# A change to a kernel

A Trainium2 kernel in raw Bass. Each change is traced through the code before it is run; then its result is given, and at the end why.

## The inputs

From the reference program:

~~~python
D_MODEL = 1024
BATCH = 1
SEQ = 256
DEPTH = 1
CHUNK = 64
M_HEADS = 4
M_HEAD_DIM = D_MODEL // M_HEADS
M_WIDTH = M_HEADS * M_HEAD_DIM
CONV_K = 4
SGU_BLOCK = 128
SGU_GROUPS = 4
SGU_WIDTH = D_MODEL
SGU_GROUP_DIM = SGU_WIDTH // SGU_GROUPS
D_FF = 2816
PROJ_SIZES = (M_WIDTH, M_WIDTH, M_WIDTH, M_WIDTH, M_HEADS, M_HEADS, 2 * SGU_WIDTH, D_MODEL, D_MODEL)
N_PROJ = 4 * M_WIDTH + 2 * M_HEADS + 2 * SGU_WIDTH + 2 * D_MODEL
RMS_EPS = 1e-6
LN_EPS = 1e-5
DEPTH_2 = 2
N_EVEN = (DEPTH_2 + 1) // 2
N_ODD = DEPTH_2 // 2
N_SUB = 3
FFN_RES = 0.5
D_FF_2 = ((8 * D_MODEL // 3 + 127) // 128) * 128
POOL_WINDOWS = (2, 4, 8, 16)
POOL_GROUPS = len(POOL_WINDOWS)
POOL_DIM = D_MODEL // 2
POOL_GROUP_DIM = POOL_DIM // POOL_GROUPS
D_SSM = D_MODEL
SSD_HEADDIM = 64
SSD_HEADS = D_SSM // SSD_HEADDIM
SSD_GROUPS = 2
D_STATE = 128
CONV_DIM = D_SSM + 2 * SSD_GROUPS * D_STATE
SSD_CHUNK = 128
IN_AB = POOL_DIM + D_SSM + CONV_DIM + SSD_HEADS
OUT_AB = POOL_DIM + D_SSM
def setup_inputs(seed=0):
    out = dict(first_inputs(seed))
    for name, value in second_inputs(seed + 1).items():
        if name != "x":
            out[name + "_2"] = value
    return out
def setup_inputs(seed=0):
    import zlib
    import numpy as np
    out = dict(_drawn_inputs(seed))
    spreads = {}
    factors = {'mlstm_conv_b': 8.0,
     'mlstm_b_igate': 8.0,
     'mlstm_head_norm_g': 4.352,
     'sgu_norm_g': 4.095,
     'sgu_norm_b': 8.0,
     'ffn2_norm_g': 3.075,
     'pool_scale_2': 7.122,
     'ssd_conv_b_2': 8.0,
     'ssd_d_2': 8.0,
     'ssd_norm_g_2': 4.354,
     'mla_q_norm_g_2': 8.0,
     'mla_kv_norm_g_2': 8.0}
    for name, (base, spread) in spreads.items():
        noise = np.random.default_rng([zlib.crc32(name.encode()), seed]).standard_normal(out[name].shape)
        drawn = base * np.exp(spread * noise) if base else spread * noise
        out[name] = __import__('jax').numpy.asarray(drawn.astype(out[name].dtype))
    for name, factor in factors.items():
        out[name] = (out[name] * factor).astype(out[name].dtype)
    return out
~~~

## The kernel

This version passes the check below. Parts that the changes do not touch are left out, as marked.

~~~python
import numpy as np
import concourse.bass as bass
from concourse import mybir
from contextlib import ExitStack
P = 128
T = 256
W = T + 2
D = 1024
KD = D // P
DFF = 2816
STEPS = DFF // 256
BLK = 2048
SLOTS = 3
HEADS_M, DH_M = 4, 256
SGU_G = 4
SSD_H, SSD_P = 16, 64
MLA_H, NOPE, ROPE = 16, 64, 32
DQ = NOPE + ROPE
NEG = -1.0e30
RMS_EPS, LN_EPS = 1e-6, 1e-5
FFN_BLOCKS = 3 * STEPS
MIX1_IN, MIX1_OUT = 32, 4
MIX2_IN, MIX2_OUT = 12, 6
MIX3_IN, MIX3_UQ, MIX3_UKV, MIX3_OUT = 4, 8, 2, 4
PHASES = [("ffn", 0, FFN_BLOCKS), ("mix1", 0, MIX1_IN + MIX1_OUT), ("ffn", 1, FFN_BLOCKS), ("final", 0, 0),
# ... lines 26 to 32 stand in the diff
PARAMS = [("g_ffn1", 8), ("g_mix", 8), ("g_ffn2", 8), ("g_final", 8), ("conv_w1", 64), ("conv_b1", 16),
          ("b_i", 1), ("b_f", 1), ("head_g", 8), ("sgu_bs", 128), ("mod_b", 144), ("norm_g2", 48),
          ("pool_scale", 4), ("conv_w2", 48), ("conv_b2", 12), ("dt_bias", 1), ("a_log", 1), ("ssd_d", 8),
          ("ssd_g", 8), ("q_g", 6), ("kv_g", 2), ("g_final2", 8), ("c", 8), ("w_if", 512), ("w_dt", 128),
          ("w_krope", 768), ("pool_w", 512), ("sgu_wT", 512)]
CONSTS = [("ident", 128), ("maskT", 128), ("ones", 128), ("rope_perm", 96), ("inv_freq", 1),
          ("pool_fix", 64), ("row_of3", 16)]
def offsets(table):
    at, o = {}, 0
    for name, width in table:
        at[name] = (o, o + width)
        o += width
    return at, o
def build_program(nc, a_x, a_pos, a_stream, a_mod, a_params, a_consts, a_sgu, a_out, phases=PHASES):
    F32, F32R, I32 = mybir.dt.float32, mybir.dt.float32r, mybir.dt.int32
    ALU, ACT, AX = mybir.AluOpType, mybir.ActivationFunctionType, mybir.AxisListType
    ds = bass.ds
    P_AT, P_N = offsets(PARAMS)
    C_AT, C_N = offsets(CONSTS)
    first_block, b0 = [], 0
    for _, _, nb in phases:
        first_block.append(b0)
        b0 += nb
    N_BLOCKS = b0
    N_GROUPS = sum(MOD_GROUPS[i] for kind, i, _ in phases if kind == "ffn")
    with ExitStack() as ctx:
        def sb(name, shape, dt=F32):
            return ctx.enter_context(nc.sbuf_tensor(name, shape, dt))
        sems = {}
        def sem(name):
            if name not in sems:
                sems[name] = ctx.enter_context(nc.semaphore(name))
            return sems[name]
        raw = sb("raw", [P, SLOTS, BLK])
        whi = sb("whi", [P, SLOTS, BLK], F32R)
        wlo = sb("wlo", [P, SLOTS, BLK], F32R)
        mod_raw = sb("mod_raw", [P, 2, BLK])
        mod_acc = sb("mod_acc", [P, D])
        mod_tab = sb("mod_tab", [P, 144])
        fold = sb("fold", [P, 32])
        ident_b = sb("ident_b", [P, P], mybir.dt.bfloat16)
        mask_b = sb("mask_b", [P, P], mybir.dt.bfloat16)
        row_parts = sb("row_parts", [96, T], mybir.dt.bfloat16)
        row_of3 = sb("row_of3", [96, 16], mybir.dt.bfloat16)
        c_act = sb("c_act", [P, KD])
        x = sb("x", [P, KD, T])
        xm_wide = sb("xm", [P, KD, W])
        xm = xm_wide[:, :, 0:T]
        sum_cols = sb("sum_cols", [P, KD, 2])
        gmod = sb("gmod", [P, KD])
        gres = sb("gres", [P, KD])
        xh = sb("xh", [P, KD, T], F32R)
        xl = sb("xl", [P, KD, T], F32R)
        std = sb("std", [P, T])
        rstd = sb("rstd", [P, T])
        params = sb("params", [P, P_N])
        consts = sb("consts", [P, C_N])
        cos96 = sb("cos96", [P, T])
        sin96 = sb("sin96", [P, T])
        perm4 = sb("perm4", [P, P])
        rows = sb("rows", [P, 5, T])
        rstats = sb("rstats", [P, 2, 12])
        cols = sb("cols", [P, 72])
        def region(**tensors):
            with ExitStack() as here:
                return [here.enter_context(nc.sbuf_tensor(name, shape, dt)) for name, (shape, dt) in tensors.items()]
        gate, hid, hid_hi, hid_lo, mod_turned, mod_part = region(
            gate=([P, 2, T], F32), hid=([P, 2, T], F32), hid_hi=([P, 2, 2, T], F32R), hid_lo=([P, 2, 2, T], F32R),
            mod_turned=([P, 32, 32], F32), mod_part=([P, 5, 32], F32))
        bank = [ctx.enter_context(nc.psum_tensor(f"bank{i}", [P, 512], F32)) for i in range(8)]
        ACC = bank[0:4]
        GATE, UP, STAT, MODP = bank[4:8]
        def pair(b):
            return b[:, :].rearrange("p (m t) -> p m t", m=2)
        def prm(name):
            lo, hi = P_AT[name]
            return params[:, lo:hi]
        def cst(name):
            lo, hi = C_AT[name]
            return consts[:, lo:hi]
# ... lines 113 to 115 left out
        def use_of(n0, i=0, per=0):
            return n0 // SLOTS + (per // SLOTS) * i
        def act_split(act, n0, i=0, per=0):
            if n0 >= N_BLOCKS:
                return
            s = slot_of(n0)
            act.wait_ge(sem(f"w_loaded{s}"), 16 * use_of(n0, i, per) + 16)
            if n0 >= SLOTS:
                act.wait_ge(sem("w_used"), n0 - SLOTS + 1 + per * i)
            act.activation(whi[:, s, :], raw[:, s, :], ACT.Copy).then_inc(sem("w_hi_ready"), 1)
        def dve_split(dve, n0, i=0, per=0):
            if n0 >= N_BLOCKS:
                return
            s = slot_of(n0)
            dve.wait_ge(sem("w_hi_ready"), n0 + 1 + per * i)
            dve.tensor_tensor(wlo[:, s, :], raw[:, s, :], whi[:, s, :].bitcast(F32), ALU.subtract)\
               .then_inc(sem("w_lo_ready"), 1)
# ... lines 133 to 169 left out
        def pe_in(pe, n0, out, i=0, per=0, first_pass_waits=None, beside=None):
            s = slot_of(n0)
            pe.wait_ge(sem("w_lo_ready"), n0 + 1 + per * i)
            if first_pass_waits is not None:
                for part in range(2):
                    for k in range(KD):
                        pe.wait_ge(sem(("xn_rounded", "xn_split")[part]), first_pass_waits + k + 1)
                        for m in range(2):
                            c = k * 256 + m * P
                            for w in ((whi, wlo) if part == 0 else (whi,)):
                                last = pe.matmul(out[:, m, :], w[:, s, c:c + P], (xh, xl)[part][:, k, :],
                                                 start=(part == 0 and k == 0 and m == 0 and w is whi),
                                                 stop=(part == 1 and k == KD - 1), skip_group_check=True)
                last.then_inc(sem("w_used"), 1)
                return
            for m in range(2):
                for k in range(KD):
                    for j, (wp, ap) in enumerate(PASSES):
                        last = pe.matmul(out[:, m, :], (whi, wlo)[wp][:, s, k * 256 + m * P:k * 256 + m * P + P],
# ... lines 189 to 191 left out
            last.then_inc(sem("w_used"), 1)
# ... lines 193 to 196 left out
        def pe_tok(pe, n0, out):
            s = slot_of(n0)
            pe.wait_ge(sem("w_lo_ready"), n0 + 1)
            for tt in range(2):
                for k in range(KD):
                    for j, (wp, ap) in enumerate(PASSES):
                        last = pe.matmul(out[:, tt, :], (xh, xl)[ap][:, k, tt * P:tt * P + P],
                                         (whi, wlo)[wp][:, s, k * 256:k * 256 + 256],
                                         start=(k == 0 and j == 0), stop=(k == KD - 1 and j == 2))
            last.then_inc(sem("w_used"), 1)
        def pe_out(pe, n0, hi, lo, first, last_block, i=0, per=0, acc=ACC, banks_free=None, between=None, beside=None):
            s = slot_of(n0)
            pe.wait_ge(sem("w_lo_ready"), n0 + 1 + per * i)
            for d in range(KD):
# ... lines 211 to 214 left out
                for kt in range(2):
                    for j, (wp, ap) in enumerate(PASSES):
                        c = kt * D + d * P
                        mm = pe.matmul(pair(acc[d // 2])[:, d % 2, :], (whi, wlo)[wp][:, s, c:c + P],
                                       (hi, lo)[ap][:, kt, :], start=(first and d % 2 == 0 and kt == 0 and j == 0),
                                       stop=(last_block and kt == 1 and j == 2), skip_group_check=True)
                if last_block and d + 1 in [hi for _, hi in X_TILES[:-1]]:
# ... lines 222 to 227 left out
        def dve_residual(dve, n, r, last, scale=None, gain=None, acc=ACC):
            dve_split_half(dve, next_stage(n), 0)
            for b, (k0, k1) in enumerate(X_TILES):
                if b < X_STEPS - 1:
                    dve.wait_ge(sem("acc_ready"), (X_STEPS - 1) * r + b + 1)
                else:
                    dve.wait_ge(sem("w_used"), last + 1)
# ... lines 235 to 392 left out
                split_index[n] = len(split_index)
        residual_index = split_index
        def mod_col(layer, j):
            c = (9 * layer + j) * KD
            return mod_tab[:, c:c + KD]
        MOD_OF = {4: (0, 0), 5: (0, 3), 6: (0, 6), 7: (1, 0), 8: (1, 3), 9: (1, 6)}
        GAIN_OF = {0: "g_ffn1", 1: "g_mix", 2: "g_ffn2", 3: "g_final", 10: "g_final2"}
        def dve_gain(dve, n):
            if n in MOD_OF:
                layer, j = MOD_OF[n]
                g = prm("norm_g2")[:, (3 * layer + j // 3) * KD:(3 * layer + j // 3 + 1) * KD]
                ins = dve.scalar_tensor_tensor(out=gmod[:, :], in0=mod_col(layer, j + 1), scalar=1.0, in1=g,
                                               op0=ALU.add, op1=ALU.mult)
                if n == AFTER_FINAL:
                    dve.memset(sum_cols[:, :, 0:1], 1.0).then_inc(sem("sum_cols_ready"), 1)
                    dve.tensor_tensor(sum_cols[:, :, 1], prm("g_final"), prm("g_final"), ALU.mult).then_inc(sem("sum_cols_ready"), 1)
                    ins.then_inc(sem("gmod_ready"), 1)
                    dve.wait_ge(sem("gmod_ready"), 1)
                    ins = dve.tensor_tensor(gmod[:, :], gmod[:, :], prm("g_final"), ALU.mult)
                ins.then_inc(sem("gmod_ready"), 1)
        def dve_phase_norm(dve, n):
            if n in MOD_OF:
                layer, j = MOD_OF[n]
                dve.wait_ge(sem("gmod_ready"), 2 + sum(m < n for m in MOD_OF))
                dve_norm(dve, n, gmod, mod_col(layer, j))
            else:
                dve_norm(dve, n, prm(GAIN_OF[n]), None, split=(n != 10))
        def dve_phase_residual(dve, n):
            last = first_block[n] + phases[n][2] - 1
            acc = ACC if phases[n][0] == "ffn" else MIX_ACC
            if n in MOD_OF:
                dve.wait_ge(sem("gres_ready"), 1 + sum(m < n for m in MOD_OF))
                dve_residual(dve, n, residual_index[n], last, gain=gres, acc=acc)
            else:
                dve_residual(dve, n, residual_index[n], last, acc=acc, scale=0.5 if n != 1 else 1.0)
        def pe_ffn(pe, n, f, groups):
            F0, S0 = first_block[n], STEPS * f
            pe_norm(pe, n)
            if S0:
                pe.wait_ge(sem("silu_done"), S0)
                pe.wait_ge(sem("hid_ready"), S0)
            pe_in(pe, F0, pair(GATE), first_pass_waits=8 * split_index[n])
            pe_apart(pe, STAT[:, 0:P])
            pe_in(pe, F0 + 1, pair(UP))
            def step(q, i, apart):
                b = F0 + 2 + 3 * q
                pe.wait_ge(sem("silu_done"), S0 + 1 + q + 2 * i)
                pe_in(pe, b, pair(GATE), i, 6)
                if apart:
                    pe_apart(pe, STAT[:, 0:P])
                pe.wait_ge(sem("hid_ready"), S0 + 1 + q + 2 * i)
                pe_in(pe, b + 1, pair(UP), i, 6)
                pe.wait_ge(sem("hid_split"), S0 + 1 + q + 2 * i)
                return b + 2
            def mod_fold():
                pe.wait_ge(sem("mod_summed"), group0[f] + groups)
                pe.wait_ge(sem("fold_ready"), 1)
                if n == AFTER_FINAL:
                    pe.wait_ge(sem("x_updated"), X_STEPS * n)
                for r in range(4):
                    parts = mod_part[:, 0:groups, :].rearrange("p g (j r) -> p r g j", r=4)[:, r]
                    mm = pe.matmul(MODP[32 * r:32 * r + 32, 0:8 * groups].rearrange("p (g j) -> p g j", j=8), fold[:, :], parts,
                                   start=True, stop=True, skip_group_check=True)
                mm.then_inc(sem("mod_reduced"), 1)
            def turn(i, first):
                for q in range(2):
                    b = step(q, i, not first and q == 0)
                    pe_out(pe, b, hid_hi[:, q], hid_lo[:, q], first and q == 0, False, i, 6)
            turn(0, True)
            with pe.Fori(1, 5) as i:
                turn(i, False)
            pe.wait_ge(sem("hid_split"), S0 + STEPS)
            pe_out(pe, F0 + 32, hid_hi[:, 0], hid_lo[:, 0], False, True, between=mod_fold if groups else None)
        def act_ffn(act, n, f, groups):
            F0, S0 = first_block[n], STEPS * f
            act_norm(act, n, shift=mod_col(MOD_OF[n][0], MOD_OF[n][1]) if n in MOD_OF else None)
            if n == TABLES_AT:
                act.dma_start(pos_i[:, :], a_pos).then_inc(sem("pos_loaded"), 16)
            if n == 0:
                act_split(act, 1)
# ... lines 473 to 494 stand in the diff
            dve_phase_norm(dve, n)
            if n == 0:
# ... lines 497 to 510 stand in the diff
                   .then_inc(sem("hid_split"), 1)
            def mod_block(q, g0, i):
                s = q % 2
                dve.wait_ge(sem(f"mod_loaded{s}"), 16 * (2 * g0 + q // 2 + 1) + 32 * i)
                for t in range(2):
                    k = 2 * q + t
                    if k == 0:
                        ins = dve.tensor_scalar(mod_acc[:, :], mod_raw[:, s, 0:D], c_act[:, 0:1], None, ALU.mult)
                    else:
                        dve.wait_ge(sem("mod_step"), 8 * g0 + k + 8 * i)
                        ins = dve.scalar_tensor_tensor(out=mod_acc[:, :], in0=mod_raw[:, s, t * D:t * D + D],
                                                       scalar=c_act[:, k:k + 1], in1=mod_acc[:, :],
                                                       op0=ALU.mult, op1=ALU.add)
                    ins.then_inc(sem("mod_step"), 1)
            def mod_sum(g0, i):
                dve.wait_ge(sem("mod_step"), 8 * g0 + 8 + 8 * i)
                dve.transpose(mod_turned[:, :, :].rearrange("p b c -> p (b c)"), mod_acc[:, :])\
                   .then_inc(sem("mod_transposed"), 1)
                dve.wait_ge(sem("mod_transposed"), g0 + 1 + i)
                dve.tensor_reduce(mod_part[:, ds(i, 1), :].rearrange("p g b -> p (g b)"), mod_turned[:, :, :], AX.X, ALU.add)\
                   .then_inc(sem("mod_summed"), 1)
            def mod_store():
                c0, c1 = 8 * group0[f], 8 * (group0[f] + groups)
                dve.wait_ge(sem("mod_reduced"), 1 + sum(MOD_GROUPS[e] > 0 for e in range(f)))
                dve.tensor_tensor(mod_tab[:, c0:c1], MODP[:, 0:8 * groups], prm("mod_b")[:, c0:c1], ALU.add)\
                   .then_inc(sem("mod_stored"), 1)
            post(F0 + 1, S0, 0)
            def turns(lo, hi, with_mod):
                g0 = group0[f]
# ... lines 540 to 546 stand in the diff
                        if with_mod:
# ... lines 548 to 560 stand in the diff
                dve.wait_ge(sem("mod_stored"), 1 + sum(MOD_GROUPS[e] > 0 for e in range(f)))
        group0, g = {}, 0
        for f in range(6):
            group0[f] = g
            g += MOD_GROUPS[f]
        MIX_ACC = (STAT, MODP, GATE, UP)
        def over(ap, shape):
            return ap.unsqueeze(1).to_broadcast(shape)
        def row_pick(n_rows, r):
            return ident[0:n_rows, r:r + 1].to_broadcast([n_rows, P])
        def act_conv(act, name, src, dst, w, b, t0):
            for m in range(2):
                act.activation(dst[:, m, :], src[:, m, :], ACT.Identity, scale=w[:, 4 * (t0 + m) + 3:4 * (t0 + m) + 4],
                               bias=b[:, t0 + m:t0 + m + 1]).then_inc(sem(name + "_start"), 1)
        def dve_conv(dve, name, src, dst, w, t0, done):
            step = 0
            for s in range(1, 4):
                for m in range(2):
                    wcol = w[:, 4 * (t0 + m) + 3 - s:4 * (t0 + m) + 4 - s]
                    if s == 1 and m == 0:
                        dve.wait_ge(sem(name + "_start"), t0 + 2)
                    elif s > 1:
                        dve.wait_ge(sem(name), done + step - 1)
                    dve.scalar_tensor_tensor(out=dst[:, m, s:T], in0=src[:, m, 0:T - s], scalar=wcol,
                                             in1=dst[:, m, s:T], op0=ALU.mult, op1=ALU.add).then_inc(sem(name), 1)
                    step += 1
        def dve_row_parts(dve, name, src, n, width=T):
            step = sem(name)
            for i, p0 in enumerate((0, 32, 64)):
                part, rest = row_parts[p0:p0 + n, 0:width], src if i == 0 else std[p0:p0 + n, 0:width]
                dve.tensor_copy(part, rest).then_inc(step, 1)
                if i < 2:
                    dve.wait_ge(step, 2 * i + 1)
                    dve.tensor_tensor(std[p0 + 32:p0 + 32 + n, 0:width], rest, part, ALU.subtract).then_inc(step, 1)
                    dve.wait_ge(step, 2 * i + 2)
        def pe_row(pe, out, h, c0, c1, start):
            return pe.matmul(out, row_of3[:, h:h + 1].to_broadcast([96, P]), row_parts[:, c0:c1], start=start, stop=True,
                             skip_group_check=True)
        def pe_mask(pe, out, which):
            lhsT, rhs = (ident_b, mask_b) if which == "maskT" else (mask_b, ident_b)
            return pe.matmul(out, lhsT[:, :], rhs[:, :], start=False, stop=True, skip_group_check=True)
        (qk, v_tok, fo, gsu, sgu_v, pre, e1, p1) = region(
            m1_qk=([P, 16, T], F32), m1_v=([P, 2, D], F32), m1_fo=([P, KD, T], F32), m1_gsu=([P, KD, T], F32),
            m1_sgu_v=([P, 2, D], F32), m1_pre=([P, 2, 2, T], F32), m1_e=([P, 2, 384], F32), m1_p=([P, 2, 384], F32))
        sgu_gb = gsu
        _, merged_hi, _, merged_lo = region(
            m1_over_q=([P, KD, T], F32), m1_merged_hi=([P, KD, T], F32R), m1_over_v=([P, 2, D], F32),
            m1_merged_lo=([P, KD, T], F32R))
        HEAD_A = {12: 0, 14: 1, 16: 2, 18: 3}
        HEAD_B = {13: 0, 15: 1, 17: 2, 19: 3}
        ROWS_AFTER, CCOLS_AFTER, MEAN_AFTER, VAR_AFTER, SPREAD_AFTER, SGU_AFTER = 8, 10, 20, 22, 23, 27
        def pe_mix1(pe, n, _):
            F0 = first_block[n]
            pe_norm(pe, n)
            def blk(j, **kw):
                if 2 <= j < 10:
                    pe.wait_ge(sem("m1_conv"), 6 * (j - 1))
                elif j >= 10:
                    pe.wait_ge(sem("m1_evac"), j - 9)
                out = pair((GATE, UP)[j % 2])
                (pe_tok if 8 <= j < 16 else pe_in)(pe, F0 + j, out, **kw)
            def gates():
                for k in range(KD):
                    mm = pe.matmul(MODP[0:64, 0:T], prm("w_if")[:, k * 64:k * 64 + 64], xm[:, k, :],
                                   start=(k == 0), stop=(k == KD - 1))
                mm.then_inc(sem("m1_gates"), 1)
            def ccols():
                pe.wait_ge(sem("m1_row"), 13)
                for tt in range(2):
                    mm = pe.matmul(STAT[:, 4 * tt:4 * tt + 4], rows[0:4, 0, tt * P:tt * P + P], ident[0:4, 0:4],
                                   start=True, stop=True)
                mm.then_inc(sem("m1_ccols"), 1)
            def head_a(h):
                if h >= 1:
                    pe.wait_ge(sem("m1_p"), h)
                else:
                    pe.wait_ge(sem("m1_silu"), 8)
                for st in range(2):
                    for k in range(2):
                        mm = pe.matmul(ACC[0][:, 256 * st:256 * st + T - P * st], qk[:, 8 + 2 * h + k, st * P:st * P + P],
# ... lines 641 to 729 left out
        def act_mix1(act, n, _):
# ... lines 731 to 763 left out
            def blk(j):
                if j >= 1:
                    act_split(act, F0 + j + 2)
# ... lines 767 to 810 left out
            act_split(act, F0 + 2)
# ... lines 812 to 833 left out
            for b in range(3):
                act_split(act, F0 + MIX1_IN + 2 + b)
            act_split_halves(act, next_stage(n))
        def dve_mix1(dve, n, _):
# ... lines 838 to 940 left out
            dve_split(dve, F0 + 2)
            for j in range(MIX1_IN):
                if j >= 1:
                    dve_split(dve, F0 + j + 2)
# ... lines 945 to 990 left out
            for b in range(3):
                dve_split(dve, F0 + MIX1_IN + 2 + b)
# ... lines 993 to 1003 left out
        def pe_mix2(pe, n, _):
# ... lines 1005 to 1102 left out
            for b in range(MIX2_OUT):
                if b < 2:
# ... lines 1105 to 1107 left out
                    hi, lo = cat_hi[:, 2 * b:2 * b + 2, :], cat_lo[:, 2 * b:2 * b + 2, :]
                else:
                    pe.wait_ge(sem("m2_split"), b - 1)
                    hi, lo = xh[:, 2 * b - 4:2 * b - 2, :], xl[:, 2 * b - 4:2 * b - 2, :]
                pe_out(pe, F0 + MIX2_IN + b, hi, lo, b == 0, b == MIX2_OUT - 1, acc=MIX_ACC, beside=beside(MIX2_IN + b))
# ... lines 1113 to 1116 left out
        def act_mix2(act, n, _):
# ... lines 1118 to 1162 left out
            act_split(act, F0 + 2)
            for j in range(MIX2_IN):
                if 1 <= j < 10:
                    act_split(act, F0 + j + 2)
                if j >= 10:
                    head(SSD_STEPS[j][0][0])
                    act_split(act, F0 + j + 2)
# ... lines 1170 to 1198 left out
            act_split(act, F0 + MIX2_IN + 2)
# ... lines 1200 to 1211 left out
            act_split(act, F0 + MIX2_IN + 3)
# ... lines 1213 to 1215 left out
            act_split(act, F0 + MIX2_IN + 4)
            round_heads(2)
            round_heads(3)
            for b in range(3, MIX2_OUT - 1):
                act_split(act, F0 + MIX2_IN + 2 + b)
            act_split_halves(act, next_stage(n))
        def dve_pooling(dve, g0):
            done = sem("m2_pool")
            fix = cst("pool_fix").rearrange("p (g t) -> p g t", g=4)
            step = 0 if g0 == 0 else 8
            dve.wait_ge(sem("m2_evac"), g0 // 2 + 1)
            for lv in range(g0 + 2):
                sh = 1 << lv
                lo = max(g0, lv)
# ... lines 1230 to 1233 left out
                dve.tensor_tensor(dst[:, lo:g0 + 2, sh:T], src[:, lo:g0 + 2, sh:T], src[:, lo:g0 + 2, 0:T - sh], ALU.add)\
                    .then_inc(done, 1)
                dve.tensor_copy(dst[:, lo:g0 + 2, 0:sh], src[:, lo:g0 + 2, 0:sh]).then_inc(done, 1)
                step += 2
            dve.wait_ge(done, step)
            for g in (g0, g0 + 1):
# ... lines 1240 to 1242 left out
            for g in (g0, g0 + 1):
# ... lines 1244 to 1247 left out
        def dve_mix2(dve, n, _):
# ... lines 1249 to 1277 left out
            dve_split(dve, F0 + 2)
            for j in range(MIX2_IN):
                if 1 <= j < 10:
                    dve_split(dve, F0 + j + 2)
                if j >= 10:
                    for q in (0, 1):
                        head(SSD_STEPS[j][q][0])
                    dve_split(dve, F0 + j + 2)
# ... lines 1286 to 1338 left out
            dve_split(dve, F0 + MIX2_IN + 2)
# ... lines 1340 to 1347 left out
            dve_split(dve, F0 + MIX2_IN + 3)
# ... lines 1349 to 1351 left out
            dve_split(dve, F0 + MIX2_IN + 4)
            rest(2)
            rest(3)
            for b in range(3, MIX2_OUT - 1):
                dve_split(dve, F0 + MIX2_IN + 2 + b)
# ... lines 1357 to 1412 left out
        def dve_tables(dve):
            TWO_PI = 2 * np.pi
            C1 = 6.28125
            C2 = float(TWO_PI - C1)
            ROUND = 1.5 * 2.0 ** 23
            LIMIT = 3.1415925
            dve.memset(perm4[:, :], 0.0).then_inc(sem("rope_pos"), 1)
            dve.wait_ge(sem("rope_pos"), 1)
            for q in range(0, P, ROPE):
                dve.tensor_copy(perm4[q:q + ROPE, q:q + ROPE], cst("rope_perm")[NOPE:DQ, NOPE:DQ]).then_inc(sem("rope_pos"), 1)
                dve.tensor_copy(cols[q:q + ROPE, 69:70], cst("inv_freq")[NOPE:DQ, :]).then_inc(sem("rope_pos"), 1)
            dve.wait_ge(sem("pos_loaded"), 16)
            dve.tensor_copy(pos_f[:, :], pos_i[:, :]).then_inc(sem("rope_pos"), 1)
            dve.wait_ge(sem("rope_pos"), 10)
            dve.tensor_scalar(pos_f[:, :], pos_f[:, :], cols[:, 69:70], None, ALU.mult).then_inc(sem("rope_pos"), 1)
            dve.wait_ge(sem("rope_pos"), 11)
            a = sem("rope_pos")
            for i, quarter in enumerate((0.0, 0.25)):
                turns, dst = turns_t[:, :], ang[:, i, :]
                dve.tensor_scalar(turns, pos_f[:, :], 1.0 / TWO_PI, quarter, ALU.mult, ALU.add).then_inc(a, 1)
                dve.wait_ge(a, 11 + 5 * i + 1)
                dve.tensor_scalar(turns, turns, ROUND, ROUND, ALU.add, ALU.subtract).then_inc(a, 1)
                dve.wait_ge(a, 11 + 5 * i + 2)
                dve.scalar_tensor_tensor(out=dst, in0=turns, scalar=-C1, in1=pos_f[:, :], op0=ALU.mult, op1=ALU.add)\
                   .then_inc(a, 1)
                dve.wait_ge(a, 11 + 5 * i + 3)
                dve.scalar_tensor_tensor(out=dst, in0=turns, scalar=-C2, in1=dst, op0=ALU.mult, op1=ALU.add)\
                   .then_inc(a, 1)
                dve.wait_ge(a, 11 + 5 * i + 4)
                dve.tensor_scalar(dst, dst, quarter * TWO_PI, LIMIT, ALU.add, ALU.min).then_inc(a, 1)
                dve.wait_ge(a, 11 + 5 * i + 5)
                dve.tensor_scalar(dst, dst, -LIMIT, None, ALU.max).then_inc(sem("rope_angle"), 1)
# ... lines 1445 to 1448 left out
        def pe_mix3(pe, n, _):
# ... lines 1450 to 1552 left out
            def turn(h):
                if h >= 1:
                    pe.wait_ge(sem("m3_pt"), h)
                pe.wait_ge(sem("m3_p"), 2 * h + 2)
                for c in range(3):
                    mm = pe.transpose(ACC[2][:, c * P:c * P + P], e3[:, h % 2, c * P:c * P + P], ident)
                mm.then_inc(sem("m3_turned"), 1)
# ... lines 1560 to 1570 left out
            def attend(h):
                if 0 <= h < MLA_H:
                    scores(h)
                if 1 <= h <= MLA_H:
                    turn(h - 1)
# ... lines 1576 to 1604 left out
        def act_mix3(act, n, _):
            F0 = first_block[n]
            act_norm(act, n, shift=mod_col(*MOD_OF[n]))
            act_split(act, F0 + 2)
# ... lines 1609 to 1616 left out
            for j in range(MIX3_IN):
                k = latent_tiles(j)
                if j >= 1:
                    act_split(act, F0 + j + 2)
# ... lines 1621 to 1691 left out
            def wide(b):
                act_split(act, F0 + OUT0 + b)
# ... lines 1694 to 1719 left out
        def dve_mix3(dve, n, _):
            F0 = first_block[n]
            dve_phase_norm(dve, n)
            def rest(b):
                i = 0 if b == 3 else b + 1
                dve.wait_ge(sem("m3_rounded"), i + 1)
                hi, lo = (kv_hi, kv_lo) if b == 3 else (xh[:, 2 * b:2 * b + 2, :], xl[:, 2 * b:2 * b + 2, :])
                dve.tensor_tensor(lo, xm[:, 2 * b:2 * b + 2, :], hi.bitcast(F32), ALU.subtract).then_inc(sem("m3_split"), 1)
# ... lines 1728 to 1746 left out
            dve_split(dve, F0 + 2)
            dve_split(dve, F0 + 3)
            dve_split(dve, F0 + 4)
# ... lines 1750 to 1752 left out
            dve_split(dve, F0 + 5)
# ... lines 1754 to 1778 left out
            def wide(b):
                dve_split(dve, F0 + OUT0 + b)
# ... lines 1781 to 1829 left out
        def _(sp):
# ... lines 1831 to 1840 left out
            full = N_BLOCKS // SLOTS
            def load(s, turn):
                sp.wait_ge(sem("w_lo_ready"), s - SLOTS + 1 + SLOTS * turn)
                sp.dma_start(raw[:, s, :], a_stream[ds(s * P + SLOTS * P * turn, P), :])\
                  .then_inc(sem(f"w_loaded{s}"), 16)
            if full > 1:
                with sp.Fori(1, full) as turn:
                    for s in range(SLOTS):
                        load(s, turn)
            for s in range(N_BLOCKS % SLOTS):
# ... lines 1851 to 1856 left out
        def _(pool):
            def load(s, turn):
                pool.dma_start(mod_raw[:, s, :], a_mod[ds(s * P + 2 * P * turn, P), :])\
                    .then_inc(sem(f"mod_loaded{s}"), 16)
            if N_GROUPS:
# ... lines 1862 to 1864 left out
                def turns(lo, hi):
                    with pool.Fori(lo, hi) as turn:
                        for s in range(2):
                            pool.wait_ge(sem("mod_step"), 2 * s + 2 - 4 + 4 * turn)
                            load(s, turn)
                before = 2 * sum(MOD_GROUPS[f] for kind, f, _ in phases[:5] if kind == "ffn")
                if len(phases) > 5:
                    turns(1, before + 1)
                    if before + 1 < 2 * N_GROUPS:
                        turns(before + 1, 2 * N_GROUPS)
                else:
                    turns(1, 2 * N_GROUPS)
# ... lines 1877 to 1927 left out
def _stream(v):
# ... lines 1929 to 1931 left out
    g0 = z0 + 2 * D
    q, k, vv, o = (mix[:, i * M:(i + 1) * M] for i in range(4))
    zu, zv, gm, gs = mix[:, z0:z0 + D], mix[:, z0 + D:g0], mix[:, g0:g0 + D], mix[:, g0 + D:g0 + 2 * D]
# ... lines 1935 to 2016 left out
~~~

## The check

Each version is built for the chip and then run in the instruction-level simulator with its race detector on. The run must end, and the outputs must be finite and agree with the reference within bounds. A version can fail by a data race, a semaphore race, a deadlock, NaN or inf, wrong values, a read of memory that it has not written, or a refusal by the build. The simulator fills memory that was never written with NaN and refuses most reads of bytes that still belong to an earlier tile.

## Change 1, to the kernel above

~~~diff
--- before.py
+++ after.py
@@ -26,7 +26,7 @@
           ("ffn", 2, FFN_BLOCKS), ("mix2", 0, MIX2_IN + MIX2_OUT), ("ffn", 3, FFN_BLOCKS),
           ("ffn", 4, FFN_BLOCKS), ("mix3", 0, MIX3_IN + MIX3_UQ + MIX3_UKV + MIX3_OUT), ("ffn", 5, FFN_BLOCKS),
           ("final", 1, 0)]
-TABLES_AT = 2
+TABLES_AT = 7
 X_TILES = ((0, 2), (2, 4), (4, 6), (6, 8))
 X_STEPS = len(X_TILES)
 MOD_GROUPS = {0: 5, 1: 5, 2: 5, 3: 3, 4: 0, 5: 0}
@@ -473,22 +473,25 @@
                 act.wait_ge(sem("params_loaded"), 16)
                 act.activation(c_act[:, :], prm("c"), ACT.Silu).then_inc(sem("c_ready"), 1)
             act_split(act, F0 + 2)
-            def post(gate_block, s, parity, i=0, per=0, ps=0):
+            def silu(gate_block, i=0, per=0):
                 act.wait_ge(sem("w_used"), gate_block + 1 + per * i)
                 act.activation(gate[:, :, :], pair(GATE), ACT.Silu).then_inc(sem("silu_done"), 1)
+            def round_hidden(s, parity, i=0, ps=0):
                 act.wait_ge(sem("hid_ready"), s + 1 + ps * i)
                 act.activation(hid_hi[:, parity], hid[:, :, :], ACT.Copy).then_inc(sem("hid_rounded"), 1)
+            silu(F0)
+            act_split(act, F0 + 3)
             if n == TABLES_AT:
                 act_tables(act)
-            post(F0, S0, 0)
+            round_hidden(S0, 0)
             with act.Fori(0, 5) as i:
                 for q in range(2):
                     b = F0 + 2 + 3 * q
-                    act_split(act, b + 1, i, 6)
                     act_split(act, b + 2, i, 6)
                     act_split(act, b + 3, i, 6)
-                    post(b, S0 + 1 + q, (1 + q) % 2, i, 6, 2)
-            act_split(act, F0 + 33)
+                    silu(b, i, 6)
+                    round_hidden(S0 + 1 + q, (1 + q) % 2, i, 2)
+                    act_split(act, b + 4, i, 6)
             act_split_halves(act, next_stage(n))
         def dve_ffn(dve, n, f, groups):
             F0, S0 = first_block[n], STEPS * f
@@ -497,14 +500,17 @@
                 dve_split(dve, 1)
                 dve.wait_ge(sem("params_loaded"), 16)
                 dve.wait_ge(sem("c_ready"), 1)
-            if n == TABLES_AT:
-                dve_tables(dve)
             dve_split(dve, F0 + 2)
             if n == AFTER_FINAL:
                 dve_final_inside(dve)
+            dve_split(dve, F0 + 3)
+            if n == TABLES_AT:
+                dve_tables(dve)
             def post(up_block, s, parity, i=0, per=0, ps=0):
                 dve.wait_ge(sem("silu_done"), s + 1 + ps * i)
                 dve.wait_ge(sem("w_used"), up_block + 1 + per * i)
+                if s > 0:
+                    dve.wait_ge(sem("hid_split"), s + ps * i)
                 dve.tensor_tensor(hid[:, :, :], gate[:, :, :], pair(UP), ALU.mult).then_inc(sem("hid_ready"), 1)
                 dve.wait_ge(sem("hid_rounded"), s + 1 + ps * i)
                 dve.tensor_tensor(hid_lo[:, parity], hid[:, :, :], hid_hi[:, parity].bitcast(F32), ALU.subtract)\
@@ -540,7 +546,6 @@
                 with dve.Fori(lo, hi) as i:
                     for q in range(2):
                         b = F0 + 2 + 3 * q
-                        dve_split(dve, b + 1, i, 6)
                         if with_mod:
                             mod_block(2 * q, g0, i)
                         dve_split(dve, b + 2, i, 6)
@@ -548,13 +553,13 @@
                             mod_block(2 * q + 1, g0, i)
                         dve_split(dve, b + 3, i, 6)
                         post(b + 1, S0 + 1 + q, (1 + q) % 2, i, 6, 2)
+                        dve_split(dve, b + 4, i, 6)
                         if with_mod and q == 1:
                             mod_sum(g0, i)
             if groups:
                 turns(0, groups, True)
             if groups < 5:
                 turns(groups, 5, False)
-            dve_split(dve, F0 + 33)
             dve_phase_residual(dve, n)
             if groups:
                 mod_store()
~~~

### Trace

1. The hunks in order.
- Hunk 1: `TABLES_AT` goes from 2 to 7, so the `pos_i` DMA, `act_tables` and `dve_tables` move to another ffn phase. It touches `pos_loaded`, `rope_pos`, `rope_angle`, `perm4`, `cols[:, 69:70]`, `pos_f` and `ang`.
- Hunk 2 (ScalarE): `post` becomes `silu` and `round_hidden`. `act_split(act, F0 + 3)` moves before the loop, `b + 1` leaves the loop, `b + 4` enters after the rounding, and `act_split(act, F0 + 33)` after the loop is gone. It touches `whi`, `gate`, `hid_hi`, `w_loaded*`, `w_hi_ready`, `silu_done` and `hid_rounded`.
- Hunk 3 (VectorE): `dve_split(dve, F0 + 3)` is added, `dve_tables` moves after it, and `post` gains a wait on `hid_split`.
- Hunk 4: `dve_split(dve, b + 1, i, 6)` leaves the loop.
- Hunk 5: `dve_split(dve, b + 4, i, 6)` enters after `post`, and `dve_split(dve, F0 + 33)` is removed.

2. Hunk 1: does phase 7 run `act_ffn`, and does it come before the user of the tables? The phases are 0 ffn0, 1 mix1, 2 ffn1, 3 final, 4 ffn2, 5 mix2, 6 ffn3, 7 ffn4, 8 mix3, 9 ffn5, 10 final. Phase 7 is an ffn and stands just before mix3, which has the MLA heads. The DMA `act.dma_start(pos_i[:, :], a_pos)` and both halves follow the same constant. Where `pos_i`, `pos_f`, `turns_t` and `ang` lie in memory is in lines left out, so their overlap with other regions stays open.

3. Hunks 2 and 3, the order around the tables. ScalarE in phase 7 runs split F0+2, `silu(F0)`, split F0+3, `act_tables`, rounding. VectorE runs split F0+2, split F0+3, `dve_tables`, `post`. Can they block each other? `silu(F0)` waits for `w_used` F0+1, which `pe_in(pe, F0, ...)` gives after the norm passes. Split F0+3 waits for `w_used` (F0+3)−3+1 = F0+1, the same value. VectorE's split F0+3 waits for `w_hi_ready` F0+4, which ScalarE gives without needing the tables. `rope_angle` then comes from VectorE, which by that point depends only on `pos_loaded`, a DMA issued earlier on ScalarE's queue. No cycle appears in the printed lines.

4. Hunk 2, ordinary trips of the loop. Take i=0, q=0, so b=F0+2.
- Split F0+4 waits for `w_used` F0+2, given by block F0+1. Split F0+5 waits for F0+3, given by block F0+2.
- The tensor engine runs block F0+2 after `silu_done` S0+1, then block F0+3 after `hid_ready` S0+1, needing `w_lo_ready` F0+4. That block was split before the loop.
- `silu(b)` waits for F0+3. `round_hidden` waits for `hid_ready` S0+2, which VectorE gives after `w_used` F0+4, so after block F0+3 has run.
- Split b+4 = F0+6 waits for `w_used` F0+4, already met.

At q=1, b=F0+5, and the block once split as b+1 = F0+6 is ready. A middle trip, i=2 q=1: b=F0+17, splits F0+19, F0+20 and then F0+21, which is the b+1 of i=3 q=0 (b=F0+20). Each block is split once, in sequence.

5. Does `silu(b)` overwrite `gate` while VectorE still reads it? ScalarE's preceding `round_hidden` has waited on `hid_ready` of the previous step, which the reading instruction increments. That wait covers the overwrite. For `hid`, VectorE's new `dve.wait_ge(sem("hid_split"), s + ps * i)` asks for s = S0+1 on the first loop trip, and the first `post` gave S0+1. For f=0 the first `post` has s=0 and skips the wait. The added wait is always satisfied by work already issued on VectorE.

6. `hid_hi[:, parity]` is rewritten two steps after its use by `pe_out`. The rounding follows `hid_ready`, which follows `w_used` of an up block issued after that older `pe_out`; the Trainium skill states that MATMULs complete in program order. Covered.

7. Hunks 2 and 5, the last trip: i=4, q=1. The block is b+4 = F0+5+4+24 = F0+33. The removed lines split exactly F0+33 once, so for a phase with a successor the coverage is the same. What happens when there is no block F0+33? The old call `act_split(act, F0 + 33)` met the guard `if n0 >= N_BLOCKS: return` with the true index. The new call passes n0 = F0+9 and carries the remaining 24 in `per * i`. The guard tests only n0.

8. Numbers for the last ffn, phase 9. Blocks: 33 (ffn0) + 36 (mix1) + 33 + 0 + 33 + 18 (mix2, 12+6) + 33 + 33 + 18 (mix3, 4+8+2+4) = 237 = F0. N_BLOCKS = 237+33 = 270, and the closing `final` adds 0. The new call has n0 = 246 < 270, so the guard lets it be built, and at i=4 it addresses block 270, one past the last (0 to 269).

9. Its waits at i=4: `w_used` 246−3+1+24 = 268, which is reached. For the load, `use_of(246, 4, 6)` = 82 + 2·4 = 90, so the wait is `w_loaded0` ≥ 16·90+16 = 1456 (246 is divisible by 3; `slot_of` is left out, and slot 0 is what `load` implies).

10. Does anything load slot 0 for the 91st time? SP has `full = 270 // 3 = 90`, and `with sp.Fori(1, full) as turn` runs turns 1 to 89. With the initial turn 0 that is 90 loads per slot. The remainder loop is `range(N_BLOCKS % SLOTS)` = `range(0)`, so nothing more. Each load adds 16, so `w_loaded0` stops at 1440, short of 1456. The start of SP's program is left out, but the turn numbering gives it one load per slot.

11. Consequence. ScalarE stops on that wait inside the last trip of phase 9, before `act_split_halves` and the final phase. VectorE runs `dve_split(dve, b + 4, i, 6)` with a wait for `w_hi_ready` 246+1+24 = 271, while ScalarE has given only 270. VectorE halts there too, before `dve_phase_residual`. Nothing later can release either, since SP has no further block to send and the increments wanted come only from those two engines.

12. Does the same call do harm earlier? In phases 0, 2, 4, 6 and 7 block F0+33 exists as the next phase's first block (ffn1's is ffn2's first, as `final` holds none), so the split is the right one. `turns(lo, hi, ...)` on VectorE covers i = 0 to 4 over its two loops, so the counts stay paired with ScalarE's until phase 9.

13. Weighing. The wait on `w_loaded0` for 1456 against 1440 is certain on every schedule and ends the run unfinished. The only other open place is the memory under the moved tables, whose lines are not printed; a fault there would be met earlier but nothing printed shows one. The forecast is a hang in the last ffn phase.

Verdict before the run: it deadlocks (chance of passing: 3 in 100).

### Result

The version deadlocked.

~~~text
DeadlockException: Deadlock detected!
simulate(): machine quiescent with 41 timeline(s) still parked — deadlock:
  core 0 I-100: parked on SemWait { wait: SyncWait { sync_type: semaphore, id: 109, ant_name: Some("x_updated"), wait_mode: sem_ge_imm, wait_value: Some(41), wait_reg: None }, receive_overhead_ns: 0 }
  core 0 I-11157: parked on SemWait { wait: SyncWait { sync_type: semaphore, id: 104, ant_name: Some("w_loaded0"), wait_mode: sem_ge_reg, wait_value: None, wait_reg: Some("Activation_tmp_11153") }, receive_overhead_ns: 4 }
  core 0 I-13329: parked on SemWait { wait: SyncWait { sync_type: semaphore, id: 213, ant_name: Some("w_hi_ready"), wait_mode: sem_ge_reg, wait_value: None, wait_reg: Some("DVE_tmp_13326") }, receive_overhead_ns: 7 }
  core 0 I-13378: parked on SemWait { wait: SyncWait { sync_type: semaphore, id: 96, ant_name: Some("barrier_Pool_Activation_PE_DVE_SP_gather"), wait_mode: sem_ge_imm, wait_value: Some(4), wait_reg: None }, receive_overhead_ns: 8 }
  core 0 I-9609: parked on SemWait { wait: SyncWait { sync_type: semaphore, id: 121, ant_name: Some("x_paired"), wait_mode: sem_ge_imm, wait_value: Some(33), wait_reg: None }, receive_overhead_ns: 29 }
[cut]
~~~

## Trying a fix

Steps 7 to 11 found this fault: the message's `Activation` wait on `w_loaded0` and `DVE` wait on `w_hi_ready` match the `b + 4` splits of nonexistent block 270. Their targets, 1456 and 271, are the trace's; the message prints only registers.

~~~diff
--- before.py
+++ after.py
@@ -485,12 +485,15 @@
                 act_tables(act)
             round_hidden(S0, 0)
-            with act.Fori(0, 5) as i:
-                for q in range(2):
-                    b = F0 + 2 + 3 * q
-                    act_split(act, b + 2, i, 6)
-                    act_split(act, b + 3, i, 6)
-                    silu(b, i, 6)
-                    round_hidden(S0 + 1 + q, (1 + q) % 2, i, 2)
-                    act_split(act, b + 4, i, 6)
+            for lo, hi in ((0, 4), (4, 5)):
+                with act.Fori(lo, hi) as i:
+                    for q in range(2):
+                        b = F0 + 2 + 3 * q
+                        act_split(act, b + 2, i, 6)
+                        act_split(act, b + 3, i, 6)
+                        silu(b, i, 6)
+                        round_hidden(S0 + 1 + q, (1 + q) % 2, i, 2)
+                        if q == 0 or hi < 5:
+                            act_split(act, b + 4, i, 6)
+            act_split(act, F0 + 33)
             act_split_halves(act, next_stage(n))
         def dve_ffn(dve, n, f, groups):
@@ -554,11 +557,14 @@
                         dve_split(dve, b + 3, i, 6)
                         post(b + 1, S0 + 1 + q, (1 + q) % 2, i, 6, 2)
-                        dve_split(dve, b + 4, i, 6)
+                        if q == 0 or hi < 5:
+                            dve_split(dve, b + 4, i, 6)
                         if with_mod and q == 1:
                             mod_sum(g0, i)
             if groups:
-                turns(0, groups, True)
-            if groups < 5:
-                turns(groups, 5, False)
+                turns(0, min(groups, 4), True)
+            if groups < 4:
+                turns(groups, 4, False)
+            turns(4, 5, groups == 5)
+            dve_split(dve, F0 + 33)
             dve_phase_residual(dve, n)
             if groups:
~~~

The last trip becomes its own loop without the `b + 4` split at q=1, and F0+33 is split after it with its true index, so the guard drops block 270 on both engines. Earlier phases still split each block once, in order. The risks are the one-trip loops, and wrong values from memory under the moved tables, which the deadlock would have hidden because outputs are compared only at the end. A pass is likely. Chance of passing: 85 in 100.

The patched version passed the check.

The patched version passed, so the one-trip loops and the tables at phase 7 hold in the simulator; it was not run on a chip. The patch cures the fault: block F0 + 33 is split after the last trip with its true index, so the guard drops it where there is none. The change keeps its aim; only in the fifth modulation trip does `mod_sum` again come before that split.

## Why change 1 failed

The rule is in the code: `if n0 >= N_BLOCKS: return` tests only `n0`, while the loop part of the block number travels in `per * i`. Before the change the splits in the loop reached F0 + 32 at most, and `act_split(act, F0 + 33)` gave the guard the true index. A chip would hang too (not run): no load exists to raise the semaphore, and the Trainium skill's page "Debugging Trainium Hangs" names unsatisfiable semaphore waits as a usual cause.

The trace in hindsight. The trace's forecast was right. Steps 7 to 10 decided it, and their numbers hold when recounted. Step 9 rested on the left-out `slot_of`, and step 10 on the left-out start of SP's program; the semaphore named in the message settles the slot. The last clause of step 11 is inexact: the increment that `w_loaded0` lacks would come from the DMA of a load, not from ScalarE or VectorE; its conclusion stands, because no such load is left. Step 13's remark that a fault under the moved tables would be met earlier holds for a race or a refused read, not for wrong values, which show only in a run that ends. The doubt of step 2 about the memory under the moved tables is settled for the simulator only: the patched version keeps `TABLES_AT = 7` and passes.

To carry over. When a split or prefetch moves into a loop, or reaches further ahead there, check whether its end-of-data guard tests the full index or only the constant part, and run the last trip of the last phase against the number of loads.
